# A change to a kernel

A Trainium2 kernel in raw Bass. Each change is traced through the code before it is run; then its result is given, and at the end why.

## The inputs

From the reference program:

~~~python
D_MODEL = 1024
BATCH = 1
SEQ = 256
DEPTH = 1
HEAD_DIM = 64
SWA_HEADS = 8
SWA_KV_HEADS = 2
SWA_GROUP = SWA_HEADS // SWA_KV_HEADS
WINDOW = 128
DIFF_HEADS = 4
DIFF_VDIM = 2 * HEAD_DIM
BLOCK = 128
D_FF = 2816
CONV_WIDTH = 3
RMS_EPS = 1e-6
NEG_INF = -1e30
SWA_Q = SWA_HEADS * HEAD_DIM
SWA_KV = SWA_KV_HEADS * HEAD_DIM
DIFF_QK = DIFF_HEADS * 2 * HEAD_DIM
DIFF_V = DIFF_HEADS * DIFF_VDIM
IN_COLS = SWA_Q + 2 * SWA_KV + 2 * DIFF_QK + DIFF_V + 2 * D_MODEL
MEM_LEN = 256
CONV_CH = 512
CONV_GROUPS = 8
MOBA_HEADS = 8
MOBA_HEAD_DIM = 64
MOBA_WIDTH = MOBA_HEADS * MOBA_HEAD_DIM
MOBA_BLOCK = 256
MOBA_TOPK = 3
MOBA_QCHUNK = 16
MEM_HEADS = 4
MEM_HEAD_DIM = 128
MEM_WIDTH = MEM_HEADS * MEM_HEAD_DIM
N_BRANCH = 3
IN_SPLITS = [CONV_CH, CONV_CH, CONV_CH, MOBA_WIDTH, MOBA_WIDTH, MOBA_WIDTH, MEM_WIDTH,
             D_MODEL, D_MODEL, D_MODEL]
IN_COLS_2 = sum(IN_SPLITS)
FFN_CONV_WIDTH = 3
EPS = 1e-6
_drawn_inputs = setup_inputs
def setup_inputs(seed=0):
    out = dict(first_inputs(seed))
    for name, value in second_inputs(seed + 1).items():
        if name != "x":
            out[name + "_2"] = value
    return out
def setup_inputs(seed=0):
    import zlib
    import numpy as np
    out = dict(_drawn_inputs(seed))
    spreads = {}
    factors = {'norm1_g': 8.0,
     'swa_sinks': 10.855,
     'diff_lambda': 2.778,
     'diff_subln_g': 8.0,
     'norm2_g': 6.901,
     'conv_b': 8.0,
     'g_mix_2': 3.044,
     'b_gate_2': 8.0,
     'conv_b_2': 24.376,
     'moba_q_gain_2': 32.643,
     'moba_k_gain_2': 31.266,
     'g_mem_2': 8.0,
     'memq_gain_2': 8.0,
     'memk_gain_2': 8.0,
     'g_ffn_2': 15.069,
     'ffn_conv_b_2': 21.249}
    for name, (base, spread) in spreads.items():
        noise = np.random.default_rng([zlib.crc32(name.encode()), seed]).standard_normal(out[name].shape)
        drawn = base * np.exp(spread * noise) if base else spread * noise
        out[name] = __import__('jax').numpy.asarray(drawn.astype(out[name].dtype))
    for name, factor in factors.items():
        out[name] = (out[name] * factor).astype(out[name].dtype)
    return out
~~~

## The kernel

This version passes the check below. Parts that the changes do not touch are left out, as marked.

~~~python
from contextlib import ExitStack
import numpy as np
import concourse.bass as bass
from concourse import mybir
ALU = mybir.AluOpType
ACT = mybir.ActivationFunctionType
F32 = mybir.dt.float32
F32R = mybir.dt.float32r
I32 = mybir.dt.int32
AX_X = mybir.AxisListType.X
P = 128
D = 1024
KT = D // P
S = 256
NT = S // P
UNIT = 2048
RAW, SPLIT = 4, 4
AHEAD = SPLIT - 1
F = 2816
FJ = F // 256
# ... lines 21 to 32 left out
def build_plan():
    plan = []
    w = 0
    def weights(n):
        nonlocal w
# ... lines 38 to 52 stand in the diff
PLAN, RAW_OF = build_plan()
FFN_HEAD = [("a", 0), ("g", 0), ("a", 1), ("g", 1), ("d", 0), ("a", 2)]
# ... lines 55 to 60 left out
IN1 = ["qa", "qa", "kava", "qd", "qd", "kd", "kd", "vd", "vd"] + ["ga"] * 4 + ["gd"] * 4
# ... lines 62 to 67 left out
ITEM_NO = {("swa", i): i for i in range(4)}
ITEM_NO.update({("diff", i): 4 + i for i in range(4)})
ITEM_NO.update({("moba", i): 8 + i for i in range(4)})
# ... lines 71 to 78 stand in the diff
for _name, (_tiles, _heads, _, _) in NORMS.items():
    STAT[_name] = (N_STAT, NT * (_tiles * _heads or 1))
    N_STAT += STAT[_name][1]
SUMMED = ("mem", "two", "final", "mix", "ffn2")
BCAST = 256
def unit_banks(w):
    for first, n in ((BR1, 4), (BR2, 6)):
        if first <= w < first + n:
            b = 2 * ((w - first + 1) % 4)
            return (b, b + 1)
    for first, b in ((WO1, 4), (WO2, 6)):
        if first <= w < first + 4:
            return ((b + w - first) % 8,)
    return (w % 3,)
def build_evacuations():
    counts, done, last_in, before = {"act": 0, "dve": 0, "x1": 0, "x5": 0}, {}, {}, {}
# ... lines 95 to 102 left out
        before[w] = {last_in[b] for b in unit_banks(w) if b in last_in}
# ... lines 104 to 106 left out
EVACUATED, BANK_BEFORE = build_evacuations()
def item_spans(kind):
# ... lines 109 to 117 stand in the diff
        base = [(nc.sbuf_base + 63) // 64 * 64]
        def place(name, shape, dt, at=None):
            n = int(np.prod(shape[1:])) * 4
            where = base[0] if at is None else at
            if at is None:
                base[0] += (n + 63) // 64 * 64
            return nc.alloc_sbuf_tensor_at(name, shape, dt, offset=where), where
        raw, _ = place("raw", [P, RAW, UNIT], F32)
        whi, _ = place("whi", [P, SPLIT, UNIT], F32R)
        wlo, _ = place("wlo", [P, SPLIT, UNIT], F32R)
        x, _ = place("x", [P, KT, S], F32)
        hhi, _ = place("hhi", [P, KT, S], F32R)
        hlo, _ = place("hlo", [P, KT, S], F32R)
        proj, _ = place("proj", [P, 14, S], F32)
        vtok, _ = place("vtok", [P, NT, 640], F32)
        kmem, kmem_at = place("kmem", [P, 4, S], F32)
        vmem, _ = place("vmem", [P, NT, 512], F32)
        mem, _ = place("mem", [P, KT, S], F32, at=kmem_at)
        yhi, y_at = place("yhi", [P, 12, S], F32R)
        ylo, ylo_at = place("ylo", [P, 12, S], F32R)
        probs, probs_at = place("probs", [P, 2, 514], F32)
        pt, pt_at = place("pt", [P, 2, 512], F32)
        dist_i, _ = place("dist_i", [P, 384], I32, at=pt_at)
        lam_in, _ = place("lam_in", [P, 4, HD], F32, at=pt_at + 2048)
        dist_swa, _ = place("dist_swa", [P, 384], F32)
        dist_diff, _ = place("dist_diff", [P, 384], F32)
        causal, _ = place("causal", [P, 384], F32)
        vec, _ = place("vec", [P, NV], F32)
        ident, _ = place("ident", [P, P], F32)
        mean_d, _ = place("mean_d", [P, P], F32)
        mean_128, _ = place("mean_128", [P, P], F32)
        mean_64, _ = place("mean_64", [P, P], F32)
        small, _ = place("small", [P, 256], F32)
# ... lines 151 to 157 stand in the diff
        conv_t, _ = place("conv_t", [P, 4, S], F32, at=scratch_at + 8 * S * 4)
        conv_u, _ = place("conv_u", [P, 4, S + 2], F32, at=scratch_at + 19 * S * 4)
        sq_lo, _ = place("sq_lo", [P, KT, S], F32, at=scratch_at)
        sq_mid, _ = place("sq_mid", [P, KT, S], F32, at=scratch_at + 8 * S * 4)
        fa, _ = place("fa", [P, 2, 2, S + 2], F32, at=scratch_at)
        fc, _ = place("fc", [P, 2, 2 * S], F32, at=scratch_at + 5 * 1024)
        fg, _ = place("fg", [P, 2, 2 * S], F32, at=scratch_at + 9 * 1024)
        fp, _ = place("fp", [P, 2, 2 * S], F32, at=scratch_at + 13 * 1024)
        cw, _ = place("cw", [P, 2, 4, 2], F32)
        fhi, _ = place("fhi", [P, 2, 2 * S], F32R, at=y_at)
        flo, _ = place("flo", [P, 2, 2 * S], F32R, at=y_at + 4096)
        ps = ctx.enter_context(nc.psum_tensor("ps", [P, 8, 512], F32))
        def f32(ap):
            return ap.bitcast(F32)
        mg = proj
        QA, KA, QD, KD = 0, (4, 13), 5, 9
        Q2, K2, QM = 0, 4, 8
# ... lines 175 to 189 stand in the diff
            return vec[:, c:c + n]
        sems = {}
        def sem(name):
            if name not in sems:
                sems[name] = ctx.enter_context(nc.semaphore(name))
            return sems[name]
        landed = [sem(f"raw_landed{i}") for i in range(RAW)]
        raw_done = sem("raw_done")
        hi_ready = sem("hi_ready")
        gemm_done = sem("gemm_done")
        emptied = {"act": sem("emptied_by_act"), "dve": sem("emptied_by_dve"),
                   "x1": sem("x1_ready"), "x5": sem("x5_ready")}
        def unit_source(w):
            for name, first in (("w_o_2", WO2), ("branches_2", BR2), ("w_in_2", WIN2), ("w_mem_kv_2", MEMKV),
                                ("w_out", WO1), ("branches", BR1), ("w_in", WIN1)):
                if w >= first:
                    return t[name][w - first]
# ... lines 207 to 212 stand in the diff
        def _(sp):
            def load(r, src, it=0):
                if r >= RAW:
                    sp.wait_ge(raw_done, it * BODY + (r - RAW + 1))
# ... lines 217 to 222 stand in the diff
                c = n - FF[f]
                if kind == "ada":
                    load(r, t["w_ada"][n])
# ... lines 226 to 235 left out
            for u in range(4):
                sp.wait_ge(sem("x6_ready"), u + 1)
                sp.dma_start(out[u], x[:, 2 * u:2 * u + 2, :].rearrange("p a b -> p (a b)")).then_inc(sem("stored"), 16)
            sp.wait_ge(sem("stored"), 16 * 4)
        @block.gpsimd
        def _(pool):
            n = 0
            def step(ins):
                nonlocal n
                n += 1
                ins.then_inc(sem("const_made"), 1)
                pool.wait_ge(sem("const_made"), n)
            step(nc.gpsimd.memset(ident[:, :], 0.0))
# ... lines 249 to 255 stand in the diff
            step(nc.gpsimd.memset(mean_64[0:64, 0:64], 1.0 / 64))
            step(nc.gpsimd.memset(mean_64[64:128, 64:128], 1.0 / 64))
            step(nc.gpsimd.iota(dist_i[:, 0:128], pattern=[[-1, 128]], base=0, channel_multiplier=1))
# ... lines 259 to 265 left out
            step(nc.gpsimd.tensor_copy(dist_swa[:, 0:128], dist_diff[:, 0:128]))
            step(nc.gpsimd.affine_select(out=dist_swa[:, 128:384], in_=dist_diff[:, 128:384], compare_op=ALU.is_ge,
                                         fill=BIG, base=127 - 128, pattern=[[1, 256]], channel_multiplier=-1))
# ... lines 269 to 276 stand in the diff
            act.dma_start(sinks, t["swa_sinks"].to_broadcast([P, 8])).then_inc(sem("sinks_landed"), 16)
            def copy(dst, src, func=ACT.Copy, **kw):
                return nc.scalar.activation(dst, src, func, **kw)
            def round_unit(w, it=0):
                if w >= NW:
                    return
                r = RAW_OF[("w", w)]
                act.wait_ge(landed[r % RAW], it * (16 * BODY // RAW) + 16 * (r // RAW + 1))
                if w >= SPLIT:
                    act.wait_ge(gemm_done, it * BODY + (w - SPLIT + 1))
                copy(whi[:, w % SPLIT, :], raw[:, r % RAW, :]).then_inc(hi_ready, 1)
            def square(src, dst, i, ready=None):
                if ready is not None:
                    act.wait_ge(ready, i + 1)
                copy(dst[:, 2 * i:2 * i + 2, :], src[:, 2 * i:2 * i + 2, :], ACT.Square).then_inc(sem("sq_ready"), 1)
            def square_all(src, dst, ready=None):
                for i in range(4):
                    square(src, dst, i, ready)
            def root(name, preload=False):
                if preload:
                    copy(eps_root, eps, ACT.Sqrt)
                (c, n), bank = STAT[name], NORMS[name][2]
                act.wait_ge(sem(f"{name}_mean"), 1)
# ... lines 300 to 306 stand in the diff
                        ins = copy(hhi[:, c, :], src[:, c, :], ACT.Identity, bias=shift[:, c:c + 1])
                    ins.then_inc(sem("hhi_ready"), 1)
            def empty(w, dst, src, func=ACT.Copy, **kw):
                act.wait_ge(gemm_done, w + 1)
# ... lines 311 to 328 stand in the diff
                act.wait_ge(sem("max_ready"), n + 1)
                for m in range(2):
                    for q, (a, b) in enumerate(item_spans(kind)):
                        src = ps[:, SCORE_BANK + m, a - 1:b - 1] if kind == "mem" else probs[:, m, a:b]
                        c = 2 * m + q
                        k = STAT["qm"][0] + 4 * i + c
                        ins = copy(probs[:, m, a:b], src, ACT.Exp, bias=nmax[:, c:c + 1], accum_out=rsum[:, c:c + 1],
                                   scale=rstd[:, k:k + 1] if kind == "mem" else 1.0)
                ins.then_inc(sem("exp_done"), 1)
            def empty_pt(item):
                act.wait_ge(sem("pt_done"), ITEM_NO[item] + 1)
                w = 512 if item[0] == "mem" else 384
                copy(pt[:, 0, 0:w], ps[:, PT_BANKS[0], 0:w]).then_inc(sem("pt0_ready"), 1)
# ... lines 342 to 353 left out
                ins.then_inc(sem("yhi_ready"), 1)
# ... lines 355 to 390 left out
                    act.wait_ge(sem("hlo_ready"), KT)
# ... lines 392 to 412 left out
            def round_merged(k, half):
                for i in range(2):
                    act.wait_ge(sem("merged"), 4 * k + 2 * half + i + 1)
                    c = 4 * half + 2 * i
                    copy(hhi[:, c:c + 2, :], mg[:, c:c + 2, :], scale=0.5).then_inc(sem("mghi_ready"), 1)
# ... lines 418 to 424 stand in the diff
                func = (ACT.Gelu, ACT.Silu)[f]
                def pad_a(c, j, b, it=0):
                    act.wait_ge(gemm_done, it * BODY + (w0 + c + 1))
# ... lines 428 to 431 left out
                    copy(fa[:, b, :, 2:S + 2], pair(ps[:, (0, 2)[b], :])).then_inc(sem(f"a_ready{f}"), 1)
                def activate(j, b, it=0):
# ... lines 434 to 436 left out
                    copy(fg[:, b, :], fc[:, b, :], func).then_inc(sem(f"act_done{f}"), 1)
# ... lines 438 to 525 left out
        def _(dve):
            V = nc.vector
            link_n = 0
            def link(ins):
                nonlocal link_n
                link_n += 1
                ins.then_inc(sem("dve_step"), 1)
                dve.wait_ge(sem("dve_step"), link_n)
# ... lines 534 to 553 stand in the diff
                r = RAW_OF[("w", w)]
                dve.wait_ge(hi_ready, it * BODY + (w + 1))
                if w >= SPLIT:
                    dve.wait_ge(gemm_done, it * BODY + (w - SPLIT + 1))
                V.tensor_tensor(wlo[:, w % SPLIT, :], raw[:, r % RAW, :], f32(whi[:, w % SPLIT, :]),
                                ALU.subtract).then_inc(raw_done, 1)
                if fold:
                    fold_after(w)
            def fold_after(w):
                r = RAW_OF[("w", w)] + 1
# ... lines 564 to 580 stand in the diff
                        if c < KT - 1:
                            link(ins)
                        else:
                            ins.then_inc(sem(f"{name}_summed"), 1)
            def invert(name):
                c, n = STAT[name]
                dve.wait_ge(sem(f"{name}_std"), 1)
                V.reciprocal(rstd[:, c:c + n], std[:, c:c + n]).then_inc(sem(f"{name}_rstd"), 1)
            def spread(name, i=0):
                dve.wait_ge(sem(f"{name}_spread"), 1)
                _, heads, _, bank = NORMS[name]
                return pair(ps[:, bank + i, :]) if heads else ps[:, bank, BCAST:BCAST + S]
            def norm_h(k, scaled, shift=None, tmp=tmp):
                for c in range(KT + 2):
                    if c < KT:
                        scaled(c).then_inc(sem("scaled_ready"), 1)
                    if c >= 2:
                        e = c - 2
                        dve.wait_ge(sem("hhi_ready"), KT * k + e + 1)
                        if shift is None:
                            ins = V.tensor_tensor(hlo[:, e, :], tmp[:, e, :], f32(hhi[:, e, :]), ALU.subtract)
                        else:
                            ins = V.scalar_tensor_tensor(out=hlo[:, e, :], in0=tmp[:, e, :], scalar=shift[:, e:e + 1],
                                                         in1=f32(hhi[:, e, :]), op0=ALU.add, op1=ALU.subtract)
                        ins.then_inc(sem("hlo_ready"), 1)
            def norm_wide(k, name, src, gcol, shift=None):
                invert(name)
# ... lines 608 to 624 stand in the diff
                V.tensor_tensor_reduce(out=lam_in[:, 2 * i, :], in0=lam_in[:, 2 * i, :], in1=lam_in[:, 2 * i + 1, :],
                                       scale=1.0, scalar=0.0, op0=ALU.mult, op1=ALU.add,
# ... lines 627 to 650 stand in the diff
                if kind == "mem":
                    dve.wait_ge(sem("scores_done"), n + 1)
                else:
# ... lines 654 to 662 left out
                    if n == 0:
                        dve.wait_ge(sem("const_made"), MADE_ALL)
# ... lines 665 to 677 left out
                for q, (a, b) in enumerate(item_spans(kind)):
                    src = ps[:, SCORE_BANK:SCORE_BANK + 2, a - 1:b - 1] if kind == "mem" else probs[:, :, a:b]
# ... lines 680 to 709 left out
            def low_pv(item):
# ... lines 711 to 713 left out
                dve.wait_ge(sem("yhi_ready"), ITEM_NO[item] + 1)
# ... lines 715 to 720 left out
                ins.then_inc(sem("ylo_ready"), 1)
# ... lines 722 to 729 left out
            for s in range(18):
                if s not in ITEMS1:
# ... lines 732 to 739 stand in the diff
                        sum_squares("mem", 1, tmp, i)
# ... lines 741 to 743 left out
                if s == 15:
                    for i in range(2):
                        r = spread("diff", i)
                        c = slice(QD + 2 * i, QD + 2 * i + 2)
                        V.scalar_tensor_tensor(out=proj[:, c, :], in0=proj[:, c, :], scalar=gdiff, in1=r,
                                               op0=ALU.mult, op1=ALU.mult).then_inc(sem("diff_out"), 1)
# ... lines 750 to 755 left out
            def merge(w, b, nbr, k, by_bank=False):
                r, half = b % nbr, b // nbr
# ... lines 758 to 783 left out
            def low_merged(k, half):
                for i in range(2):
                    dve.wait_ge(sem("mghi_ready"), 4 * k + 2 * half + i + 1)
                    c = slice(4 * half + 2 * i, 4 * half + 2 * i + 2)
                    V.scalar_tensor_tensor(out=hlo[:, c, :], in0=mg[:, c, :], scalar=0.5, in1=f32(hhi[:, c, :]),
                                           op0=ALU.mult, op1=ALU.subtract).then_inc(sem("mglo_ready"), 1)
            def merge_all(b0, nbr, o0, k):
# ... lines 791 to 797 left out
                low_merged(k, 1)
# ... lines 799 to 804 stand in the diff
                bank = ps[:, unit_banks(w)[0], :]
                for i in range(2):
                    c = 2 * u + i
                    ins = V.scalar_tensor_tensor(out=x[:, c, :], in0=bank[:, S * i:S * i + S],
# ... lines 809 to 815 stand in the diff
                if u in (1, 2):
                    split_low(w + AHEAD)
# ... lines 818 to 820 left out
            def ffn(f):
# ... lines 822 to 826 left out
                def convolve(j, b, it=0):
# ... lines 828 to 833 left out
                    for tap in range(3):
                        for c in range(2):
                            dst = fc[:, b, S * c:S * c + S]
                            src = fa[:, b, c, tap:tap + S]
                            if tap == 0:
                                V.tensor_scalar(dst, src, cw[:, b, 0, c:c + 1], cw[:, b, 3, c:c + 1],
                                                ALU.mult, ALU.add).then_inc(conv_step, 1)
# ... lines 841 to 847 left out
                def gate_it(c, j, b, it=0):
                    dve.wait_ge(sem(f"act_done{f}"), it * STEPS + (j + 1))
                    dve.wait_ge(gemm_done, it * BODY + (w0 + c + 1))
                    V.tensor_tensor(fp[:, b, :], fg[:, b, :], ps[:, (1, 3)[b], :], ALU.mult)\
                        .then_inc(sem(f"glu_done{f}"), 1)
                    dve.wait_ge(sem(f"fhi_ready{f}"), it * STEPS + (j + 1))
# ... lines 854 to 861 stand in the diff
                                                                   scalar=col("g_mem_2", c), in1=r,
                                                                   op0=ALU.mult, op1=ALU.mult), tmp=mg)
# ... lines 864 to 876 left out
            def w_down_summed(f, u):
                if u < 3:
                    dve.wait_ge(sem(f"bank_summed{f}"), u + 1)
# ... lines 880 to 885 stand in the diff
                    c = 2 * u + i
# ... lines 887 to 979 left out
        def _(pe):
            mm = nc.tensor.matmul
            def three(out_, whi_, wlo_, ahi, alo, start, stop, weights_move=False, **kw):
                terms = [(whi_, ahi), (whi_, alo), (wlo_, ahi)]
                for i, (w_, a_) in enumerate(terms):
                    l, r = (a_, w_) if weights_move else (w_, a_)
                    ins = mm(out_, l, r, start=start and i == 0, stop=stop and i == 2, **kw)
                return ins
            def begin(w):
                pe.wait_ge(raw_done, RAW_OF[("w", w)] + 1)
                for v in sorted(BANK_BEFORE.get(w, ())):
                    e, n = EVACUATED[v]
                    pe.wait_ge(emptied[e], n)
            def wt(ring, w, kt, c, n, width):
                return ring[:, w % SPLIT, kt * width + c:kt * width + c + n]
# ... lines 995 to 1010 left out
            def both_channels(w, ready, bank=None):
                b = unit_banks(w)[0] if bank is None else bank
                for kt in range(KT):
                    pe.wait_ge(ready[0], ready[1] + (kt // ready[2]) + 1)
                    for i in range(2):
                        for n, (w_, a_) in enumerate(((whi, hhi), (whi, hlo), (wlo, hhi))):
                            ins = mm(ps[:, b, S * i:S * i + S], wt(w_, w, kt, P * i, P, 256), a_[:, kt, :],
                                     start=kt == 0 and i == 0 and n == 0, stop=kt == KT - 1 and n == 2,
                                     skip_group_check=True)
                ins.then_inc(gemm_done, 1)
            def statistics(name, src, ready=None):
                tiles, heads, bank, _ = NORMS[name]
                mean = mean_64[:, 0:P:64] if heads == 2 else (mean_128 if heads else mean_d)[:, 0:1]
                if name in SUMMED:
                    pe.wait_ge(sem(f"{name}_summed"), 1)
                    for tt in range(NT):
                        ins = mm(ps[:, bank, tt:tt + 1], src[:, 0, P * tt:P * tt + P], mean, start=True, stop=True)
                    ins.then_inc(sem(f"{name}_mean"), 1)
                    return
                for c in range(tiles):
                    if c % 2 == 0:
                        pe.wait_ge(ready[0], ready[1] + c // 2 + 1)
                    for tt in range(NT):
                        if heads:
                            at = (c * NT + tt) * heads
                            ins = mm(ps[:, bank, at:at + heads], src[:, c, P * tt:P * tt + P], mean, start=True, stop=True)
                        else:
                            ins = mm(ps[:, bank, tt:tt + 1], src[:, c, P * tt:P * tt + P], mean,
                                     start=c == 0 and tt == 0, stop=c == KT - 1, skip_group_check=True)
                ins.then_inc(sem(f"{name}_mean"), 1)
            def broadcast(name, first=0):
                tiles, heads, _, bank = NORMS[name]
                at = STAT[name][0]
                pe.wait_ge(sem(f"{name}_rstd"), 1)
                for c in range(first, tiles if heads else 1):
                    for tt in range(NT):
                        b, to = (bank + (c - first) // 2, S * (c % 2)) if heads else (bank, BCAST)
                        rows = P // (heads or 1)
                        for h in range(heads or 1):
                            k = at + (c * NT + tt) * (heads or 1) + h
# ... lines 1051 to 1073 stand in the diff
                if n:
                    pe.wait_ge(sem("exp_done"), n)
# ... lines 1076 to 1084 left out
                for m in range(2):
# ... lines 1086 to 1094 left out
                    first = 256 if kind == "mem" else 128
# ... lines 1096 to 1098 left out
                ins.then_inc(sem("scores_done"), 1)
            def turn_probs(item):
# ... lines 1101 to 1108 stand in the diff
                for m in range(1 if kind == "diff" else 2):
                    b = PT_BANKS[m]
# ... lines 1111 to 1117 left out
            def values(item):
# ... lines 1119 to 1123 left out
                if n:
                    pe.wait_ge(sem("yhi_ready"), n)
                    pe.wait_ge(sem("ylo_ready"), two_map_items(n - 1) if n - 1 < 4 or n - 1 >= 8 else 4)
                if kind == "diff" and i == 0:
# ... lines 1128 to 1135 stand in the diff
                    elif kind == "diff":
                        o, v = ps[:, PV_BANK, 0:S], vtok[:, :, P * i:P * i + P]
# ... lines 1138 to 1149 left out
            def slot(w, items, s, halves):
# ... lines 1151 to 1154 left out
                if s in items:
                    score_maps(items[s])
# ... lines 1157 to 1169 stand in the diff
                        positions(w, i, 0, 256, ps[:, b, 256 * i:256 * i + 256], last=i == 1)
                    elif kind == "kava" and i == 0:
                        channels(w, 0, 256, hhi, hlo, KT)
                    elif kind == "kava":
                        for tt in range(2):
# ... lines 1175 to 1184 stand in the diff
                if s == 13:
                    statistics("diff", proj[:, KD:KD + 4, :], (sem("yhi_ready"), 6))
                if s == 14:
                    broadcast("diff")
            def branch(w, tile0, waits, last=False):
# ... lines 1190 to 1192 left out
                for i in range(4):
                    channels(w, i, 512, yhi[:, tile0:tile0 + 4, :], ylo[:, tile0:tile0 + 4, :], 4, last=i == 3,
# ... lines 1195 to 1215 stand in the diff
                w0 = FF[f]
                def up(c, kind, j, it=0):
                    w = w0 + c
                    pe.wait_ge(raw_done, it * BODY + (RAW_OF[("w", w)] + 1))
                    if j >= 2:
                        pe.wait_ge(sem(f"a_ready{f}" if kind == "a" else f"glu_done{f}"), it * STEPS + (j - 1))
                    bank = 2 * (j % 2) + (kind == "g")
# ... lines 1223 to 1231 stand in the diff
                    w = w0 + c
                    first = j == 0 and isinstance(it, int)
                    pe.wait_ge(raw_done, it * BODY + (RAW_OF[("w", w)] + 1))
# ... lines 1235 to 1243 left out
                    ins.then_inc(gemm_done, 1)
# ... lines 1245 to 1251 stand in the diff
                        up(c, kind, j, it)
                for c, (kind, j) in enumerate(FFN_HEAD):
# ... lines 1254 to 1260 left out
            def memory_values(u, tt):
                positions(MEMKV + 2 + u, tt, 0, 256, ps[:, unit_banks(MEMKV + 2 + u)[0], 256 * tt:256 * tt + 256],
                          last=tt == 1)
            begin(MEMKV)
            both_channels(MEMKV, (sem("hlo_ready"), KT * 2, 1))
# ... lines 1266 to 1289 left out
                    both_channels(w, (sem("hlo_ready"), KT * 3, 1))
# ... lines 1291 to 1309 left out
def kernel(**inputs):
# ... lines 1311 to 1317 left out
    def branch_units(ws):
        return np.stack([w.reshape(4, P, 2, 512).transpose(2, 1, 0, 3).reshape(2, P, UNIT) for w in ws], axis=1)\
# ... lines 1320 to 1331 stand in the diff
        "w_up": column_units(a["w_up"][0]),
# ... lines 1333 to 1336 left out
        "w_up_2": column_units(a["w_up_2"]),
# ... lines 1338 to 1343 stand in the diff
    }
# ... lines 1345 to 1353 left out
~~~

## The check

Each version is built for the chip and then run in the instruction-level simulator with its race detector on. The run must end, and the outputs must be finite and agree with the reference within bounds. A version can fail by a data race, a semaphore race, a deadlock, NaN or inf, wrong values, a read of memory that it has not written, or a refusal by the build. The simulator fills memory that was never written with NaN and refuses most reads of bytes that still belong to an earlier tile.

## Change 1, to the kernel above

~~~diff
--- before.py
+++ after.py
@@ -38,15 +38,19 @@
         for _ in range(n):
             plan.append(("w", w))
             w += 1
-    after = {-1: range(8)}
+    after = {}
     for a, at in enumerate((3, 4, 5, 6, 7, 9, 11, 13, 14, 15, 16, 17, 24, 25, 27, 28), 8):
         after[at] = (a,)
-    for i in range(-1, NW):
-        if i >= 0:
-            weights(1)
+    for i in range(FIRST):
+        plan.extend([("ada", 2 * i), ("ada", 2 * i + 1)])
+        weights(1)
+    plan.extend([("ada", a) for a in range(2 * FIRST, 8)])
+    for i in range(FIRST, NW):
+        weights(1)
         plan.extend(("ada", a) for a in after.get(i, ()))
     raw_of = {e: r for r, e in enumerate(plan)}
     return plan, raw_of
+FIRST = 3
 WIN1, BR1, WO1, FFN1, MEMKV = 0, 17, 21, 25, 58
 WIN2, BR2, WO2, FFN2 = 62, 88, 94, 98
 NW = 131
@@ -71,8 +75,10 @@
 ITEM_NO.update({("mem", i): 12 + i for i in range(2)})
 Y_TILE = {"swa": 0, "moba": 4}
 SCORE_BANK, PT_BANKS, PV_BANK = 4, (3, 6), 7
-MOD_AT = {m: (7, 384 + 8 * m) for m in range(6)}
-MOD_AT[2] = MOD_AT[5] = (3, 0)
+TURN_BANK = 4
+START_STEPS = ([(0, kt) for kt in (0, 1)] + [(0, kt) for kt in (2, 3)] + [(1, kt) for kt in (0, 1, 2, 3)]
+               + [(w, kt) for w in (0, 1) for kt in (4, 5)] + [(2, kt) for kt in range(6)]
+               + [(w, kt) for kt in (6, 7) for w in range(FIRST)])
 NORMS = {"mem": (KT, 0, 3, 3), "one": (KT, 0, 6, 6), "two": (KT, 0, 3, 3), "final": (KT, 0, 3, 3), "mix": (KT, 0, 6, 6),
          "ffn2": (KT, 0, 3, 3), "memk": (4, 1, 4, 4), "diff": (4, 1, 4, 4), "qk": (8, 2, 4, 4), "qm": (4, 1, 6, None)}
 STAT, N_STAT = {}, 0
@@ -109,9 +115,7 @@
     return {"mem": [(1, 257), (257, 513)], "swa": [(0, 129), (129, 386)]}.get(kind, [(1, 129), (129, 385)])
 def two_map_items(n):
     return n + 1 if n < 4 else n - 3
-MOD_SLOTS = {5: 2, 14: 3}
-MOD_PV = {3: 8}
-MADE_IDENT, MADE_EPS, MADE_MATRICES, MADE_DIST, MADE_ALL = 2, 3, 9, 11, 18
+MADE_IDENT, MADE_EPS, MADE_MATRICES, MADE_DIST, MADE_ALL = 2, 3, 8, 10, 17
 def two_blocks(nc, t, out):
     ctx = ExitStack()
     with ctx:
@@ -151,7 +155,10 @@
         std, _ = place("std", [P, N_STAT], F32)
         rstd, _ = place("rstd", [P, N_STAT], F32)
         _, scratch_at = place("scratch", [P, 24, S], F32)
-        ada = [place(f"ada{i}", [P, D], F32, at=a + 8 * S * 4)[0] for i, a in enumerate((y_at, ylo_at))]
+        cs, _ = place("cs", [P, D], F32, at=ylo_at + 8 * S * 4)
+        csig, _ = place("csig", [P, D], F32, at=probs_at)
+        xt, _ = place("xt", [P, NT, D], F32, at=scratch_at)
+        xn, _ = place("xn", [P, NT, D], F32, at=scratch_at + 8 * S * 4)
         gate, _ = place("gate", [P, 24, S], F32, at=scratch_at)
         tmp, _ = place("tmp", [P, KT, S], F32, at=scratch_at + 16 * S * 4)
         conv_c, _ = place("conv_c", [P, 4, S], F32, at=scratch_at + 12 * S * 4)
@@ -175,15 +182,14 @@
         mod = small[:, 0:48]
         gs1, gs2 = small[:, 48:56], small[:, 56:64]
         half_bg = small[:, 64:88]
-        cs = small[:, 88:96]
-        csig = small[:, 96:104]
+        mean_sq = small[:, 88:90]
         sinks = small[:, 104:112]
         nmax, rsum, rinv = small[:, 112:116], small[:, 116:120], small[:, 120:124]
         neglam = small[:, 124:125]
         lam_d, lam_e, lam_s = small[:, 126:128], small[:, 128:130], small[:, 130:131]
         gdiff, gmoba, gmem = small[:, 131:132], small[:, 132:133], small[:, 133:134]
         eps = small[:, 134:135]
-        one, eps_root = small[:, 135:136], small[:, 140:141]
+        eps_root = small[:, 140:141]
         rlam = small[:, 136:138]
         def col(name, i=0, n=1):
             c = COLUMN[name] + i
@@ -207,6 +213,8 @@
         def ffn_source(f, kind, j):
             array = t[("w_down", "w_down_2")[f] if kind == "d" else ("w_up", "w_up_2")[f]]
             return array.rearrange("u p n -> p u n")[:, bass.ds(j + (FJ if kind == "g" else 0), 1), :]
+        def ada_folded(m):
+            return RAW_OF["ada", 7 if m < 2 else 4 * m + 3] + 1
         block = ctx.enter_context(nc.Block())
         FF = [FFN1, FFN2]
         @block.sync
@@ -217,6 +225,8 @@
                 dst = raw[:, r % RAW:r % RAW + 1, :] if len(src.shape) == 3 else raw[:, r % RAW, :]
                 sp.dma_start(dst, src).then_inc(landed[r % RAW], 16)
             for r, (kind, n) in enumerate(PLAN):
+                if (kind, n) == ("w", 6):
+                    sp.dma_start(x[:, :, :].rearrange("p a b -> p (a b)"), t["x"]).then_inc(sem("x_landed"), 16)
                 if (kind, n) == ("w", 8):
                     sp.dma_start(mem[:, :, :].rearrange("p a b -> p (a b)"), t["mem_2"]).then_inc(sem("mem_landed"), 16)
                 f = 1 if n >= FFN2 else 0
@@ -249,7 +259,6 @@
             step(nc.gpsimd.affine_select(out=ident[:, :], in_=ident[:, :], compare_op=ALU.not_equal, fill=1.0,
                                          base=0, pattern=[[-1, P]], channel_multiplier=1))
             step(nc.gpsimd.memset(eps, EPS))
-            step(nc.gpsimd.memset(one, 1.0))
             step(nc.gpsimd.memset(mean_d[:, :], 1.0 / D))
             step(nc.gpsimd.memset(mean_128[:, :], 1.0 / 128))
             step(nc.gpsimd.memset(mean_64[:, :], 0.0))
@@ -269,8 +278,9 @@
             assert n == MADE_ALL
         @block.scalar
         def _(act):
+            act.dma_start(cs[:, :], t["c"].to_broadcast([P, D])).then_inc(sem("c_landed"), 16)
             act.dma_start(vec[:, :], t["vectors"]).then_inc(sem("vec_landed"), 16)
-            act.dma_start(x[:, :, :].rearrange("p a b -> p (a b)"), t["x"]).then_inc(sem("x_landed"), 16)
+            act.dma_start(xt[:, :, :], t["x_rows"].rearrange("(a p) b -> p a b", p=P)).then_inc(sem("xt_landed"), 16)
             act.dma_start(lam_in[:, :, :].rearrange("p a b -> p (a b)"),
                           t["diff_lambda"].rearrange("o a b -> o (a b)").to_broadcast([P, 4 * HD]))\
                 .then_inc(sem("lam_landed"), 16)
@@ -300,7 +310,7 @@
                 copy(std[:, c:c + n], ps[:, bank, 0:n], ACT.Sqrt, bias=eps).then_inc(sem(f"{name}_std"), 1)
             def round_h(k, shift=None, src=tmp):
                 for c in range(KT):
-                    act.wait_ge(sem("scaled_ready"), KT * k + c + 1)
+                    act.wait_ge(sem("scaled_ready"), KT * (k - 1) + c + 1)
                     if shift is None:
                         ins = copy(hhi[:, c, :], src[:, c, :])
                     else:
@@ -311,18 +321,34 @@
                 copy(dst, src, func, **kw).then_inc(emptied["act"], 1)
             def pair(bank):
                 return bank.rearrange("p (a b) -> p a b", a=2)
-            act.wait_ge(sem("vec_landed"), 16)
-            copy(csig, col("c", n=8), ACT.Sigmoid).then_inc(sem("csig_ready"), 1)
-            act.wait_ge(sem("x_landed"), 16)
-            square_all(x, sq_lo)
+            def first_tile(i):
+                act.wait_ge(sem("first_gain"), i + 1)
+                if i == 0:
+                    act.wait_ge(sem("x_turned"), 1)
+                src = ps[:, TURN_BANK + i // 2, S * (i % 2):S * (i % 2) + S]
+                copy(hhi[:, i, :], src, ACT.Identity, scale=gs1[:, i:i + 1], bias=mod[:, i:i + 1])
+                copy(tmp[:, i, :], src, ACT.Identity, scale=gs1[:, i:i + 1], bias=mod[:, i:i + 1])\
+                    .then_inc(sem("hhi_ready"), 1)
+            act.wait_ge(sem("c_landed"), 16)
+            copy(csig[:, :], cs[:, :], ACT.Sigmoid).then_inc(sem("csig_ready"), 1)
+            act.wait_ge(sem("xt_landed"), 16)
+            for tt in range(NT):
+                copy(xn[:, tt, :], xt[:, tt, :], ACT.Square, scale=D ** -0.5, accum_out=mean_sq[:, tt:tt + 1])\
+                    .then_inc(sem("mean_sq"), 1)
             act.wait_ge(sem("const_made"), MADE_EPS)
-            root("one", preload=True)
+            copy(eps_root, eps, ACT.Sqrt)
+            act.wait_ge(sem("mean_sq"), NT)
+            c_one = STAT["one"][0]
+            copy(std[:, c_one:c_one + NT], mean_sq, ACT.Sqrt, bias=eps).then_inc(sem("one_std"), 1)
+            act.wait_ge(sem("one_rstd"), 1)
+            for tt in range(NT):
+                copy(xn[:, tt, :], xt[:, tt, :], scale=rstd[:, c_one + tt:c_one + tt + 1]).then_inc(sem("xn_ready"), 1)
             act.wait_ge(sem("lam_dots"), 2)
             copy(lam_e, lam_d, ACT.Exp).then_inc(sem("lam_exp"), 1)
-            round_unit(0)
-            round_unit(1)
-            round_h(0)
-            round_unit(2)
+            for i in range(KT):
+                first_tile(i)
+                if i % 2 and i // 2 < FIRST:
+                    round_unit(i // 2)
             def exps(item):
                 kind, i = item
                 n = ITEM_NO[item]
@@ -418,7 +444,7 @@
             merge_and_project(BR1, 2, WO1, 0, "x1_ready")
             root("two", preload=True)
             round_unit(WO1 + 3 + AHEAD)
-            act.wait_ge(sem("mods_ready"), 4)
+            act.wait_ge(raw_done, ada_folded(3))
             round_h(1, shift=mod[:, 24:32])
             def ffn(f):
                 w0 = FF[f]
@@ -534,20 +560,14 @@
             def pair(bank):
                 return bank.rearrange("p (a b) -> p a b", a=2)
             def fold_ada(a):
-                r, m, k = RAW_OF[("ada", a)], a // 4, a % 4
-                acc = ada[m % 2]
-                if k == 0 and m >= 2:
-                    dve.wait_ge(sem("mod_done"), m - 1)
+                r, m, q = RAW_OF[("ada", a)], a // 4, a % 4
+                columns = (a, 8 + a) if a < 8 else (8 * m + 2 * q, 8 * m + 2 * q + 1)
                 dve.wait_ge(landed[r % RAW], 16 * (r // RAW + 1))
-                src = raw[:, r % RAW, :].rearrange("p (a b) -> p a b", a=2)
-                if k:
-                    dve.wait_ge(raw_done, RAW_OF[("ada", a - 1)] + 1)
-                    link(V.scalar_tensor_tensor(out=acc[:, :], in0=src[:, 0, :], scalar=cs[:, 2 * k:2 * k + 1],
-                                                in1=acc[:, :], op0=ALU.mult, op1=ALU.add))
-                else:
-                    link(V.tensor_scalar(acc[:, :], src[:, 0, :], cs[:, 0:1], None, ALU.mult))
-                V.scalar_tensor_tensor(out=acc[:, :], in0=src[:, 1, :], scalar=cs[:, 2 * k + 1:2 * k + 2],
-                                       in1=acc[:, :], op0=ALU.mult, op1=ALU.add).then_inc(raw_done, 1)
+                for half, c in enumerate(columns):
+                    piece = raw[:, r % RAW, D * half:D * half + D]
+                    ins = V.tensor_tensor_reduce(out=piece, in0=piece, in1=cs[:, :], scale=1.0, scalar=col("b_ada", c), op0=ALU.mult,
+                                                 op1=ALU.add, accum_out=mod[:, c:c + 1])
+                ins.then_inc(raw_done, 1)
             def split_low(w, it=0, fold=True):
                 if w >= NW:
                     return
@@ -564,17 +584,12 @@
                 while r < len(PLAN) and PLAN[r][0] == "ada":
                     fold_ada(PLAN[r][1])
                     r += 1
-            def mods(m):
-                dve.wait_ge(sem("mod_done"), m + 1)
-                bank, c = MOD_AT[m]
-                V.tensor_tensor(mod[:, 8 * m:8 * m + 8], ps[:, bank, c:c + 8],
-                                col("b_ada", 8 * m, 8), ALU.add).then_inc(sem("mods_ready"), 1)
-                dve.wait_ge(sem("mods_ready"), m + 1)
             def gains(dst, m, name):
+                dve.wait_ge(raw_done, ada_folded(m))
                 link(V.scalar_tensor_tensor(out=dst, in0=mod[:, 8 * m:8 * m + 8], scalar=1.0, in1=col(name, n=8),
                                             op0=ALU.add, op1=ALU.mult))
             def sum_squares(name, n, src, i):
-                dve.wait_ge(sem("sq_ready"), 4 * n + i + 1)
+                dve.wait_ge(sem("sq_ready"), 4 * (n - 1) + i + 1)
                 for c in (2 * i, 2 * i + 1):
                     if c:
                         ins = V.tensor_tensor(src[:, 0, :], src[:, 0, :], src[:, c, :], ALU.add)
@@ -608,17 +623,23 @@
                 r = spread(name)
                 norm_h(k, lambda c: V.scalar_tensor_tensor(out=tmp[:, c, :], in0=src[:, c, :], scalar=gcol(c), in1=r,
                                                            op0=ALU.mult, op1=ALU.mult), shift)
+            def first_gain(i):
+                fold_ada(i)
+                dve.wait_ge(raw_done, RAW_OF["ada", i] + 1)
+                V.scalar_tensor_tensor(out=gs1[:, i:i + 1], in0=mod[:, 8 + i:9 + i], scalar=1.0, in1=col("norm1_g", i),
+                                       op0=ALU.add, op1=ALU.mult).then_inc(sem("first_gain"), 1)
+            def first_low(i):
+                dve.wait_ge(sem("hhi_ready"), i + 1)
+                V.tensor_tensor(hlo[:, i, :], tmp[:, i, :], f32(hhi[:, i, :]), ALU.subtract).then_inc(sem("hlo_ready"), 1)
+            dve.wait_ge(sem("c_landed"), 16)
+            dve.wait_ge(sem("csig_ready"), 1)
+            link(V.tensor_tensor(cs[:, :], cs[:, :], csig[:, :], ALU.mult))
             dve.wait_ge(sem("vec_landed"), 16)
-            dve.wait_ge(sem("csig_ready"), 1)
-            link(V.tensor_tensor(cs, col("c", n=8), csig, ALU.mult))
-            fold_ada(0)
-            fold_ada(1)
             V.tensor_scalar(gdiff, col("diff_subln_g"), 1.0 - LAM_INIT, None, ALU.mult)
             V.tensor_scalar(gmoba, col("moba_q_gain_2"), col("moba_k_gain_2"), HD ** -0.5, ALU.mult, ALU.mult)
             V.tensor_scalar(gmem, col("memq_gain_2"), col("memk_gain_2"), P ** -0.5, ALU.mult, ALU.mult)
             V.tensor_scalar(half_bg, col("b_gate_2", n=24), 0.5, None, ALU.mult)
-            fold_ada(2)
-            fold_ada(3)
+            first_gain(0)
             invert("one")
             dve.wait_ge(sem("lam_landed"), 16)
             for i in range(2):
@@ -627,24 +648,16 @@
                                        accum_out=lam_d[:, i:i + 1]).then_inc(sem("lam_dots"), 1)
             dve.wait_ge(sem("const_made"), MADE_DIST)
             V.tensor_copy(dist_diff[:, :], dist_i[:, :]).then_inc(sem("dist_float"), 1)
-            fold_ada(4)
-            r = spread("one")
-            for c in range(KT):
-                ins = V.tensor_tensor(tmp[:, c, :], x[:, c, :], r, ALU.mult)
-            link(ins)
+            first_gain(1)
+            for i in range(2, KT + 2):
+                first_low(i - 2)
+                if i % 2 == 0 and i // 2 <= FIRST:
+                    split_low(i // 2 - 1, fold=False)
+                if i < KT:
+                    first_gain(i)
             dve.wait_ge(sem("lam_exp"), 1)
             link(V.tensor_tensor(lam_s, lam_e[:, 0:1], lam_e[:, 1:2], ALU.subtract))
             link(V.tensor_scalar(neglam, lam_s, LAM_INIT, -1.0, ALU.add, ALU.mult))
-            for a in (5, 6, 7):
-                fold_ada(a)
-            mods(0)
-            split_low(0)
-            mods(1)
-            gains(gs1, 1, "norm1_g")
-            norm_h(0, lambda c: V.tensor_scalar(tmp[:, c, :], tmp[:, c, :], gs1[:, c:c + 1], mod[:, c:c + 1],
-                                                ALU.mult, ALU.add))
-            split_low(1)
-            split_low(2)
             def scores(item):
                 kind, i = item
                 n = ITEM_NO[item]
@@ -732,8 +745,6 @@
                     split_low(WIN1 + s + AHEAD)
                 if s - 2 in ITEMS1:
                     low_pv(ITEMS1[s - 2])
-                if s in MOD_SLOTS:
-                    mods(MOD_SLOTS[s])
                 attention(ITEMS1, s, WIN1 + s + AHEAD)
                 if s == 12:
                     for i in range(4):
@@ -799,6 +810,8 @@
                 split_low(o0 + AHEAD - 1)
                 split_low(o0 + AHEAD)
             merge_all(BR1, 2, WO1, 0)
+            dve.wait_ge(sem("x_landed"), 16)
+            dve.wait_ge(raw_done, ada_folded(2))
             for u in range(4):
                 w = WO1 + u
                 dve.wait_ge(gemm_done, w + 1)
@@ -809,7 +822,6 @@
                                                  scalar=mod[:, 16 + c:17 + c], in1=x[:, c, :], op0=ALU.mult, op1=ALU.add)
                 ins.then_inc(sem("x1_ready"), 1)
                 if u == 0:
-                    mods(4)
                     gains(gs2, 4, "norm2_g")
                 if u >= 1:
                     sum_squares("two", 2, mg, u - 1)
@@ -854,8 +866,6 @@
                     V.tensor_tensor(flo[:, b, :], fp[:, b, :], f32(fhi[:, b, :]), ALU.subtract)\
                         .then_inc(sem(f"flo_ready{f}"), 1)
                 def slot(c, kind, j, it=0):
-                    if f == 0 and c == 3 * FJ - 3:
-                        mods(5)
                     if f == 0 and c == 3 * FJ - 1:
                         r = spread("mem")
                         norm_h(2, lambda c: V.scalar_tensor_tensor(out=mg[:, c, :], in0=mem[:, c, :],
@@ -880,6 +890,7 @@
                 else:
                     dve.wait_ge(gemm_done, FF[f] + 3 * FJ)
             ffn(0)
+            dve.wait_ge(raw_done, ada_folded(5))
             for u in range(4):
                 w_down_summed(0, u)
                 for i in range(2):
@@ -1051,23 +1062,34 @@
                             ins = mm(ps[rows * h:rows * h + rows, b, to + P * tt:to + P * tt + P],
                                      rstd[:, k:k + 1].to_broadcast([P, rows]), ident[:, :], start=True, stop=True)
                 ins.then_inc(sem(f"{name}_spread"), 1)
-            def mod_sums(m):
-                pe.wait_ge(raw_done, RAW_OF[("ada", 4 * m + 3)] + 1)
-                if m:
-                    pe.wait_ge(sem("mods_ready"), m)
-                if MOD_PV.get(m):
-                    pe.wait_ge(sem("yhi_ready"), MOD_PV[m])
-                    pe.wait_ge(sem("ylo_ready"), min(4, MOD_PV[m]))
-                bank, at = MOD_AT[m]
+            def first_units():
+                begun = set()
+                for w, kt in START_STEPS:
+                    if w not in begun:
+                        pe.wait_ge(raw_done, RAW_OF["w", w] + 1)
+                        begun.add(w)
+                    pe.wait_ge(sem("hlo_ready"), kt + 1)
+                    b = unit_banks(w)[0]
+                    first, last = kt == 0, kt == KT - 1
+                    for i in range(1 if IN1[w] == "kava" else 2):
+                        ins = three(ps[:, b, S * i:S * i + S], wt(whi, w, kt, P * i, P, 256), wt(wlo, w, kt, P * i, P, 256),
+                                    hhi[:, kt, :], hlo[:, kt, :], first and i == 0, last, skip_group_check=True)
+                    if IN1[w] == "kava":
+                        for tt in range(NT):
+                            ins = three(ps[:, b, S + P * tt:S + P * tt + P], wt(whi, w, kt, P, P, 256),
+                                        wt(wlo, w, kt, P, P, 256), hhi[:, kt, P * tt:P * tt + P],
+                                        hlo[:, kt, P * tt:P * tt + P], False, last, weights_move=True,
+                                        skip_group_check=True)
+                    if last:
+                        ins.then_inc(gemm_done, 1)
+            pe.wait_ge(sem("const_made"), MADE_MATRICES)
+            for tt in range(NT):
+                pe.wait_ge(sem("xn_ready"), tt + 1)
                 for c in range(KT):
-                    ins = mm(ps[:, bank, at + c:at + c + 1], ada[m % 2][:, P * c:P * c + P],
-                             one, start=True, stop=True)
-                ins.then_inc(sem("mod_done"), 1)
-            pe.wait_ge(sem("const_made"), MADE_MATRICES)
-            statistics("one", sq_lo, (sem("sq_ready"), 0))
-            broadcast("one")
-            mod_sums(0)
-            mod_sums(1)
+                    at = S * (c % 2) + P * tt
+                    ins = nc.tensor.transpose(ps[:, TURN_BANK + c // 2, at:at + P], xn[:, tt, P * c:P * c + P], ident[:, :])
+            ins.then_inc(sem("x_turned"), 1)
+            first_units()
             def score_maps(item):
                 kind, i = item
                 n = ITEM_NO[item]
@@ -1101,8 +1123,6 @@
                 kind, i = item
                 n = ITEM_NO[item]
                 pe.wait_ge(sem("probs_ready"), n + 1)
-                if n == 0:
-                    pe.wait_ge(sem("mods_ready"), 3)
                 if n:
                     pe.wait_ge(sem("pt0_ready"), n)
                     pe.wait_ge(sem("pt1_ready"), two_map_items(n - 1) if n - 1 < 4 or n - 1 >= 8 else 4)
@@ -1128,8 +1148,6 @@
                     pe.wait_ge(emptied["act"], EVACUATED[WIN1 + 8][1])
                 if kind == "moba" and i == 0:
                     pe.wait_ge(emptied["act"], EVACUATED[WIN2 + 5][1])
-                if kind in ("swa", "diff"):
-                    pe.wait_ge(sem("mods_ready"), mods_before[0])
                 for m in range(1 if kind == "diff" else 2):
                     if kind == "swa":
                         o, v = ps[64 * m:64 * m + 64, PV_BANK, 0:S], vtok[:, :, 512 + 64 * (i // 2):576 + 64 * (i // 2)]
@@ -1157,13 +1175,9 @@
                 halves(1)
                 if s - 1 in items:
                     values(items[s - 1])
-            mods_before = [2]
-            for s in range(17):
+            for s in range(FIRST, 17):
                 w = WIN1 + s
                 kind = IN1[s]
-                if s in MOD_SLOTS:
-                    mod_sums(MOD_SLOTS[s])
-                    mods_before[0] = MOD_SLOTS[s] + 1
                 b = unit_banks(w)[0]
                 def halves(i):
                     if kind == "vd":
@@ -1175,10 +1189,6 @@
                             positions(w, tt, P, P, ps[:, b, S + P * tt:S + P * tt + P], last=tt == 1)
                     else:
                         channels(w, i, 256, hhi, hlo, KT, last=i == 1)
-                if s == 0:
-                    begin(w)
-                    both_channels(w, (sem("hlo_ready"), 0, 1))
-                    continue
                 slot(w, ITEMS1, s, halves)
                 if s == 13:
                     statistics("mem", tmp)
@@ -1195,21 +1205,15 @@
                              signal=sem("first_bank_done") if last and i == 1 else None)
             def project_merged(o0, k, name):
                 for u in range(4):
-                    if k == 0 and u == 3:
-                        pe.wait_ge(sem("mods_ready"), 5)
                     begin(o0 + u)
                     if u == 0:
                         both_channels(o0, (sem("mglo_ready"), 4 * k, 2))
-                        if k == 0:
-                            mod_sums(4)
                         continue
                     for i in range(2):
                         channels(o0 + u, i, 256, hhi, hlo, KT, last=i == 1)
                 statistics(name, mg)
                 broadcast(name)
             for u in range(4):
-                if u == 2:
-                    pe.wait_ge(sem("mods_ready"), 4)
                 branch(BR1 + u, 4 * (u % 2), [(sem("ylo_ready"), 4)] if u == 0 else [(sem("ydlo_ready"), 2)], last=u == 3)
             project_merged(WO1, 0, "two")
             def ffn(f):
@@ -1223,9 +1227,6 @@
                     if c == 0:
                         both_channels(w, (sem("hlo_ready"), KT * (1, 4)[f], 1), bank)
                         return
-                    if c == 3 * FJ - 3 and f == 0:
-                        pe.wait_ge(sem("glu_done0"), FJ - 1)
-                        mod_sums(5)
                     for i in range(2):
                         channels(w, i, 256, hhi, hlo, KT, last=i == 1, bank=bank)
                 def down(c, j, it=0):
@@ -1245,7 +1246,7 @@
                 def slot_(c, kind, j, it=0):
                     if kind == "d":
                         if f == 0 and c == 3 * FJ - 2:
-                            pe.wait_ge(sem("mods_ready"), 6)
+                            pe.wait_ge(sem("glu_done0"), FJ - 1)
                             broadcast("mem")
                         down(c, j, it)
                     else:
@@ -1320,12 +1321,16 @@
             .reshape(2 * len(ws), P, UNIT)
     def row_units(w):
         return w.reshape(FJ, 2, P, D).transpose(0, 2, 1, 3).reshape(FJ, P, UNIT)
+    def ada_units(w):
+        u = w.T.reshape(6, KT, P, D)
+        pairs = [(u[0, i], u[1, i]) for i in range(KT)] + [(u[m, 2 * q], u[m, 2 * q + 1]) for m in range(2, 6) for q in range(4)]
+        return np.stack([np.concatenate(p, axis=1) for p in pairs])
     def channel_major(v):
         return v[0].T.reshape(KT, P, S).transpose(1, 0, 2).reshape(P, KT * S)
     doubled = {n: np.concatenate([a[n], a[n]]) for n in ("moba_q_gain_2", "moba_k_gain_2")}
     arrays = {
         "w_mem_kv_2": column_units(a["w_mem_kv_2"]),
-        "w_ada": a["w_ada"][0].reshape(4, 2, P, 6, D).transpose(3, 0, 2, 1, 4).reshape(24, P, UNIT),
+        "w_ada": ada_units(a["w_ada"][0]),
         "w_in": column_units(a["w_in"][0]),
         "branches": branch_units([a["w_branch_swa"][0], a["w_branch_diff"][0]]),
         "w_out": column_units(a["w_out"][0]),
@@ -1338,6 +1343,8 @@
         "w_down_2": row_units(a["w_down_2"]),
         "vectors": np.concatenate([doubled.get(n, a[n]).reshape(-1, P) for n in _VECTORS]).T,
         "x": channel_major(a["x"]),
+        "x_rows": a["x"][0],
+        "c": a["c"],
         "mem_2": channel_major(a["mem_2"]),
         "swa_sinks": a["swa_sinks"],
         "diff_lambda": a["diff_lambda"],
~~~

### Trace

1. The diff, hunk by hunk.
 - `build_plan`: the order of ada units 0 to 7 and weight units 0 to 2 in the `raw` ring. `FIRST = 3`.
 - `MOD_AT`, `MOD_SLOTS`, `MOD_PV` go. `TURN_BANK = 4` and `START_STEPS` come. Constant counts drop by one.
 - `ada` goes. `cs`, `csig`, `xt`, `xn` come as aliases in `ylo`, `probs`, scratch. `mean_sq` takes `small[:, 88:90]`.
 - SP: `x` loads at unit 6. Pool: the `one` memset goes. ACT: DMAs of `c` and `x_rows`.
 - `round_h` and `sum_squares` counts shift by one norm.
 - ACT prologue: row mean squares, `xn`, `first_tile`. DVE: `fold_ada` becomes a reduction; `first_gain`, `first_low`.
 - PE: `mod_sums` and its waits go; transposes and `first_units` come.
 - Host: `ada_units`, `x_rows`, `c`.

2. The ring. The new plan starts ada0, ada1, w0, ada2, ada3, w1, ada4, ada5, w2, ada6, ada7, w3, at r = 0 to 11. Previously w3 also had r = 11, so every later position is unchanged, and with it the loop arithmetic on `BODY`. Does DVE raise `raw_done` in that order? It calls `first_gain(0)`, `first_gain(1)`; at i=2 `split_low(0)` then ada2; i=3 ada3; i=4 `split_low(1)` then ada4; i=5 ada5; i=6 `split_low(2)` then ada6; i=7 ada7. At i=8, `i // 2 <= FIRST` is 4 <= 3, false. The order equals the plan, and `fold=False` prevents a second fold.

3. Can the prologue hang? `first_tile(0)` needs `first_gain` 1 and `x_turned`. `x_turned` needs both `xn_ready`, which need `one_rstd`; DVE gives that in `invert("one")`, after `first_gain(0)` and on `one_std`. ACT also waits `lam_dots` 2, which DVE gives before `first_gain(1)`. `split_low(0)` at i=2 waits `hi_ready` 1; ACT rounds unit 0 after `first_tile(1)`, needing `first_gain` 2, already given. `split_low(1)` at i=4 needs `first_tile(3)` and gain 4, given at i=3. `split_low(2)` at i=6 needs gain 6, given at i=5. Load r=8 needs `raw_done` 5, which is ada3. No cycle.

4. `first_units`. Steps run (0,0..3), (1,0..3), (0,4),(0,5),(1,4),(1,5), (2,0..5), then kt 6 and 7 for w 0, 1, 2. Waits on `raw_done` are 3, 6, 9; `hlo_ready` goes to 8. No operand producer for these units waits on `gemm_done`, because w < `SPLIT`. `gemm_done` rises for 0, 1, 2 in order at kt=7. Each unit has its own bank, 0, 1, 2; `start` is set only on the first matmul there. Does the unit 2 position group lose a start? The Trainium skill's PSUM page says `first_mm` clears bits over the whole bank, and a later write without it overwrites where the bit is clear. The columns from S on are therefore overwritten first, then summed.

5. Slots 1 and 2 no longer call `slot(...)`. Could an item be lost? Scores at slot s precede unit s's own matmuls; the first item needs K from unit 2 (`kava`), so an item at s <= 2 would wait on a later matmul of the same queue. `ITEMS1` itself is left out.

6. Transposes. `at = S * (c % 2) + P * tt` in bank `4 + c // 2`; `first_tile(i)` reads bank `4 + i // 2` at `S * (i % 2)`, all 256 tokens. These match for c = 0, 3 and 7. Source and output are fp32, so no narrow write arises. May scores overwrite bank 4 while ACT reads? ACT's reads precede `hhi_ready` 8, DVE then gives `hlo_ready` 8, and PE waits for that at kt=7. Closed for banks 4 to 7.

7. Aliases. `xt` covers scratch bytes 0 to 8191, `xn` 8192 to 16383, `tmp` starts at 16384: disjoint. `csig` is 4096 bytes inside `probs` (4112); its DVE read finishes at the `link`, before DVE's visible `scores` work. `cs` covers `ylo` tiles 8 to 11. Does anything write there before ada 23? Block 1 branches use tiles `4 * (u % 2)` plus four, so 0 to 7, and FFN aliases lie in `yhi`. ada 23 follows unit 28; block 2 starts at 58. ACT reads `cs` before `csig_ready`, then DVE overwrites it.

8. `fold_ada`. Unit a < 8 holds `(u[0, i], u[1, i])`, columns a and 8 + a. For m=3, q=2, unit 14 holds rows 4 and 5, columns 28 and 29. Host and kernel agree. `scalar=col("b_ada", c)` starts the sum; the earlier call passes 0.0 there. A [P, 1] operand is a legal DVE scalar form by the Trainium skill's vector page; whether this builder argument takes one is not printed. The first half has no increment, but the second on the same FIFO does.

9. Statistics. Square with scale `D ** -0.5` summed gives the mean; sqrt with eps, reciprocal, scaling by token partition. `gs1` is (1 + scale) times gain, bias is the shift. `hhi` and `tmp` come from one expression; `hlo` is their difference. STAT["one"] has two columns.

10. Counts. `one` no longer raises `sq_ready` or `scaled_ready`, hence (n - 1) and (k - 1). It still raises `hhi_ready` and `hlo_ready` by 8, and later uses keep KT * k. Pool: two, eps 3, four matrices steps plus mean_d make 8. Hidden users of `sq_ready` are not visible.

11. Removed waits. `mods_ready` guarded banks 7 and 3 against `mods` reads, which no longer exist. Bank 7 at WO1 u=3 keeps `begin`'s evacuation wait; BR1 u=2 follows `ydlo_ready`. `broadcast("mem")` writes bank 3, and the `glu_done0` wait of FJ - 1 = 10, covering j = 9, moved there. Consumers of mod: m=2 and m=5 wait `ada_folded` on DVE, m=3 on ACT, m=4 in `gains`. Units 8 to 19 fold by weight unit 17, 20 to 23 by 28.

12. `x` is loaded at unit 6 and first read at WO1 after `x_landed`; ACT squares come after `x1_ready`.

13. Weighing. No fault follows from the printed lines. The riskiest new accesses are ACT's reads of banks 4 to 7 before scores, closed by `pe.wait_ge(sem("hlo_ready"), kt + 1)`. The residue is the pointer `scalar` of the reduction and unseen counts. The forecast is that the version passes.

Verdict before the run: it passes the check (chance of passing: 83 in 100).

### Result

The version passed the check.

## Why change 1 passed

A near version failed with a data race:

~~~text
RaceCondition: Single-core race (core 0)
WRITE(ada_out_78) without proper synchronization with prior op WRITE(ada_out_78) which is DVE instruction #6, but this WRITE is only synchronized with DVE instructions through #1.
Prior Instruction I-1634 : DVE TENSOR_TENSOR_REDUCE wait:S[raw_landed0]>=16 out=[dt.float32@ada_out_78_set:[[1024, 128], [1, 1024]], dt.float32@small_74_set:[[256, 128], [1, 1]]] in=[dt.float32@raw_49_set:[[8192, 128], [1, 1024]], dt.float32@cs_79_set:[[1024, 128], [1, 1024]], dt.float32@vec_69_set:[[325, 128], [1, 1]], 1] isa_opcode=174 verify=True op_name=TENSOR_TENSOR_REDUCE rd1_en=True subdim=0 shape=CustomDveShape.TTSS imm2=0.0 row=1 perf_max=0 stateful=False 
[cut]
~~~

From that version to this one:

~~~diff
--- before.py
+++ after.py
@@ -156,5 +156,4 @@
         rstd, _ = place("rstd", [P, N_STAT], F32)
         _, scratch_at = place("scratch", [P, 24, S], F32)
-        ada_out, _ = place("ada_out", [P, D], F32, at=y_at + 8 * S * 4)
         cs, _ = place("cs", [P, D], F32, at=ylo_at + 8 * S * 4)
         csig, _ = place("csig", [P, D], F32, at=probs_at)
@@ -566,6 +565,6 @@
                 dve.wait_ge(landed[r % RAW], 16 * (r // RAW + 1))
                 for half, c in enumerate(columns):
-                    ins = V.tensor_tensor_reduce(out=ada_out[:, :], in0=raw[:, r % RAW, D * half:D * half + D],
-                                                 in1=cs[:, :], scale=1.0, scalar=col("b_ada", c), op0=ALU.mult,
+                    piece = raw[:, r % RAW, D * half:D * half + D]
+                    ins = V.tensor_tensor_reduce(out=piece, in0=piece, in1=cs[:, :], scale=1.0, scalar=col("b_ada", c), op0=ALU.mult,
                                                  op1=ALU.add, accum_out=mod[:, c:c + 1])
                 ins.then_inc(raw_done, 1)
~~~

The place that could most easily have broken is the throwaway product of `tensor_tensor_reduce` in `fold_ada`. DVE issues two of these per unit back to back, and only the second carries `ins.then_inc(raw_done, 1)`. The line that keeps it right is `piece = raw[:, r % RAW, D * half:D * half + D]`, used as both `out` and `in0`. Each half writes only its own 1024 elements, the sums go to separate columns of `mod`, and the next load into that slot waits on `raw_done`.

The near version sent every product to one `ada_out`. Its message reports a WRITE of `ada_out_78` after a prior WRITE by DVE #6, with DVE synchronised only through #1. Counting the prologue, #1 is the linked `cs` product, #2 to #5 are the four `V.tensor_scalar` calls, and #6 is the first fold half, which agrees with its `S[raw_landed0]>=16`. The second access is not named; likely it is the second half of the same unit.

The rule comes from the message: two DVE writes of the same bytes need proper synchronization between them, a wait or an explicit drain, and queue order does not count. Of wrong data from a missing wait between two instructions of this engine, the Trainium skill's vector page measures the read-after-write case only; what two such writes do on a chip was not run.

The trace in hindsight. The forecast was right. One premise is too wide: step 5 puts the scores before all of unit s's own matmuls, but `slot` prints `score_maps(items[s])` directly before `halves(1)`, so only the second half, which ends the unit with `last=i == 1`, is shown to follow them; step 5's conclusion does not need more. Step 8 was the one that touched the deciding lines, but it tested the columns, the scalar and the increment; it never asked where the product goes or whether the two halves' `out` regions overlap. Step 13 therefore named the transposes' banks, not this write, as the riskiest access. The result settles step 8's doubt about `scalar=col("b_ada", c)`: the build accepts it, and the near run's message shows the `vec` operand in the instruction. It also settles step 10's doubt about hidden users of `sq_ready`, and step 5's about slots 1 and 2, which rested on the left-out `ITEMS1`; step 12's order of the ACT squares rested on left-out lines too.

To carry over. When a DVE reduction is added for its accumulator alone, check the region its unused elementwise output writes: the checker counts back-to-back DVE writes of the same bytes as a race unless a wait or an explicit drain separates them.
